# A change to a kernel

A Trainium2 kernel in Tile. Each change is traced through the code before it is run; then its result is given, and at the end why.

## The inputs

From the reference program:

~~~python
D_MODEL = 1024
BATCH = 1
SEQ = 1024
DEPTH = 1
ATTN_HEAD_DIM = 64
ATTN_HEADS = D_MODEL // ATTN_HEAD_DIM
ATTN_KV_HEADS = ATTN_HEADS // 4
ATTN_GROUP = ATTN_HEADS // ATTN_KV_HEADS
WINDOW = 128
MLSTM_HEADS = 8
MLSTM_V_DIM = D_MODEL // MLSTM_HEADS
MLSTM_QK_DIM = MLSTM_V_DIM // 2
MLSTM_CHUNK = 64
CONV_WIDTH = 4
GATE_SOFTCAP = 15.0
D_FF = ((8 * D_MODEL // 3 + 127) // 128) * 128
FFN_RESIDUAL_WEIGHT = 0.5
NORM_EPS = 1e-6
SZ_AQ = ATTN_HEADS * ATTN_HEAD_DIM
SZ_AK = ATTN_KV_HEADS * ATTN_HEAD_DIM
SZ_AV = ATTN_KV_HEADS * ATTN_HEAD_DIM
SZ_MQ = MLSTM_HEADS * MLSTM_QK_DIM
SZ_MK = MLSTM_HEADS * MLSTM_QK_DIM
SZ_MV = MLSTM_HEADS * MLSTM_V_DIM
SZ_MO = MLSTM_HEADS * MLSTM_V_DIM
SZ_MI = MLSTM_HEADS
SZ_MF = MLSTM_HEADS
SZ_GATES = 2 * D_MODEL
F_OFFSET = SPLIT_POINTS[7]
IN_WIDTH = SPLIT_POINTS[8] + SZ_GATES
kernel_name = "hybrid_swa_mlstm_macaron_block"
_drawn_inputs = setup_inputs
def setup_inputs(seed: int = 0) -> dict:
    key = jax.random.key(seed)
    ks = jax.random.split(key, 24)
    f32 = jnp.float32
    def dense(k, fan_in, fan_out):
        return jax.random.normal(k, (DEPTH, fan_in, fan_out), f32) * fan_in ** -0.5
    def gain(k, shape):
        return 1.0 + 0.05 * jax.random.normal(k, shape, f32)
    b_in = 0.02 * jax.random.normal(ks[7], (DEPTH, IN_WIDTH), f32)
    f_bias = jnp.linspace(3.0, 6.0, MLSTM_HEADS, dtype=f32)
    b_in = b_in.at[:, F_OFFSET:F_OFFSET + SZ_MF].add(f_bias)
    return {
        "x": jax.random.normal(ks[0], (BATCH, SEQ, D_MODEL), f32),
        "ffn1_norm": gain(ks[1], (DEPTH, D_MODEL)),
        "ffn1_w_gate": dense(ks[2], D_MODEL, D_FF),
        "ffn1_w_up": dense(ks[3], D_MODEL, D_FF),
        "ffn1_w_down": dense(ks[4], D_FF, D_MODEL),
        "mix_norm": gain(ks[5], (DEPTH, D_MODEL)),
        "w_in": dense(ks[6], D_MODEL, IN_WIDTH),
        "b_in": b_in,
        "attn_sinks": 0.5 * jax.random.normal(ks[8], (DEPTH, ATTN_HEADS), f32),
        "mlstm_conv": jax.random.normal(ks[9], (DEPTH, CONV_WIDTH, SZ_MQ + SZ_MK), f32) * CONV_WIDTH ** -0.5,
        "mlstm_head_norm": gain(ks[10], (DEPTH, MLSTM_HEADS, MLSTM_V_DIM)),
        "w_proj_attn": dense(ks[11], SZ_AQ, D_MODEL),
        "w_proj_mlstm": dense(ks[12], SZ_MV, D_MODEL),
        "w_out": dense(ks[13], D_MODEL, D_MODEL),
        "ffn2_norm": gain(ks[14], (DEPTH, D_MODEL)),
        "ffn2_w_gate": dense(ks[15], D_MODEL, D_FF),
        "ffn2_w_up": dense(ks[16], D_MODEL, D_FF),
        "ffn2_w_down": dense(ks[17], D_FF, D_MODEL),
        "final_norm": gain(ks[18], (D_MODEL,)),
    }
def setup_inputs(seed=0):
    import zlib
    import numpy as np
    out = dict(_drawn_inputs(seed))
    spreads = {}
    factors = {'attn_sinks': 23.659, 'mlstm_head_norm': 4.208, 'ffn2_norm': 3.009}
    for name, (base, spread) in spreads.items():
        noise = np.random.default_rng([zlib.crc32(name.encode()), seed]).standard_normal(out[name].shape)
        drawn = base * np.exp(spread * noise) if base else spread * noise
        out[name] = __import__('jax').numpy.asarray(drawn.astype(out[name].dtype))
    for name, factor in factors.items():
        out[name] = (out[name] * factor).astype(out[name].dtype)
    return out
~~~

## The kernel

This version passes the check below. Parts that the changes do not touch are left out, as marked.

~~~python
from contextlib import ExitStack
import numpy as np
import concourse.bacc as bacc
import concourse.bass as bass
import concourse.tile as tile
from concourse import mybir
from concourse._compat import with_exitstack
from concourse.bass_utils import run_bass_kernel_spmd
F32 = mybir.dt.float32
R32 = mybir.dt.float32r
AF = mybir.ActivationFunctionType
OP = mybir.AluOpType
AX = mybir.AxisListType
PSUM = bass.MemoryType.PSUM
D = 1024
KT = D // 128
# ... lines 17 to 27 stand in the diff
EPS = 1e-6
NEG = -1e30
NF = 42
AV_K = (slice(0, 3), slice(3, 6), slice(6, 8))
ATT_US = 1.4
BUB = 2
GATE_US = 3.9
# ... lines 35 to 37 left out
LM_US = 2.0
G1_FILL = (range(0, 1), range(1, 3), range(3, 5), range(5, 8))
ATT_FILL = (range(0, 4), range(4, 8))
T_AQ, T_AK, T_MQ, T_MK, T_MO, T_G = 0, 8, 10, 14, 18, 26
class Weights:
    def __init__(self, nc, pool):
        self.nc, self.pool = nc, pool
# ... lines 45 to 53 stand in the diff
            raw = self.pool.tile([128, UNIT], F32, name="wraw", bufs=2)
            v = raw[:, :a * b].rearrange("p (a b) -> p a b", b=b)
            self.nc.sync.dma_start(v, src)
# ... lines 57 to 63 stand in the diff
            a, b = v.shape[1:]
            hi = self.pool.tile([128, UNIT], R32, name="whi", bufs=4)
            hv = hi[:, :a * b].rearrange("p (a b) -> p a b", b=b)
            self.nc.scalar.activation(hv, v, AF.Copy)
# ... lines 68 to 74 stand in the diff
            a, b = v.shape[1:]
            lo = self.pool.tile([128, UNIT], R32, name="wlo", bufs=4)
            lv = lo[:, :a * b].rearrange("p (a b) -> p a b", b=b)
            (self.nc.gpsimd if self.on_pool else self.nc.vector).tensor_sub(lv, v, hv.bitcast(F32))
            self.parts[self.whole] = (hv, lv)
            self.whole += 1
            self.load_to(self.whole + 2)
    def mid(self):
        self.split_to(self.split)
    def get(self, key, ahead=2):
        i = self.next
        assert self.plan[i][0] == key, (self.plan[i][0], key)
        self.next += 1
        self.split_to(i + ahead)
        self.hi_to(i + 1 + ahead)
        return self.parts.pop(i)
@with_exitstack
def layer(ctx, tc, I, out):
    nc = tc.nc
    ctx.enter_context(tc.manual_schedule())
    consts = ctx.enter_context(tc.tile_pool(name="consts", bufs=1))
    slots = ctx.enter_context(tc.tile_pool(name="slots", bufs=1))
# ... lines 97 to 106 stand in the diff
        for k in range(2):
            W.plan.append((("mv", t, k), I["wmv"][t, k]))
    def plan_mix():
        for k in range(3):
            W.plan.append((("av", k), I["wav"][:, AV_K[k]]))
        for p in range(2):
            plan_tile(T_AK + p)
# ... lines 114 to 118 left out
        for d in range(KT):
            W.plan.append((("pa", d), I["wpa"][d]))
        plan_tile(T_MO), plan_tile(T_MO + 1)
        plan_tile(T_MQ + 1), plan_tile(T_MK + 1), plan_mv(1)
        for t in range(4):
            if t < 3:
                plan_tile(T_MO + 2 * t + 2), plan_tile(T_MO + 2 * t + 3)
            for j in G1_FILL[t]:
                plan_tile(T_G + 8 + j)
            if t < 2:
                plan_tile(T_MQ + t + 2), plan_tile(T_MK + t + 2), plan_mv(t + 2)
# ... lines 130 to 140 stand in the diff
    nc.scalar.dma_start(gains, I["gains"])
    mean = const("mean", [128, 2])
    nc.vector.memset(mean, 1.0 / D)
    mhalf = const("mhalf", [128, 8])
    nc.vector.memset(mhalf, -0.5)
    ident = const("ident", [128, 128])
    iot = slots.tile([128, 16 * HS], F32, name="s2")
# ... lines 148 to 150 left out
    xd = dram.tile([2, 128, KT, HS], F32, name="xd")
    late = {}
    def late_consts(pool):
        t = pool.tile([128, HS], F32, name="nsq", bufs=nbufs(pool))
        j0, j1 = t[:, :256], t[:, 256:]
        nc.gpsimd.iota(j0, pattern=[[1, 256]], base=0, channel_multiplier=-1, allow_small_or_imprecise_dtypes=True)
        def cc(name, shape, dt=F32):
            return const(name, [128] + shape, dt)
        binf = cc("binf", [NF])
        nc.scalar.dma_start(binf, I["binf"])
        bav = cc("bav", [272])
        nc.scalar.dma_start(bav, bass.AP(tensor=I["bav"].tensor, offset=I["bav"].offset, ap=[[0, 128], [1, 272]]))
        sink = cc("sink", [16])
        nc.scalar.dma_start(sink, bass.AP(tensor=I["sinks"].tensor, offset=I["sinks"].offset, ap=[[0, 128], [1, 16]]))
        conv = cc("conv", [8, 4])
        nc.scalar.dma_start(conv, I["conv"])
        hgain = cc("hgain", [8])
        nc.scalar.dma_start(hgain, I["hgain"])
        yield
        bhalf = cc("bhalf", [NF])
        nc.vector.tensor_scalar(bhalf, binf, 0.5, None, op0=OP.mult)
        identr = cc("identr", [128], R32)
        amask = cc("amask", [2, 256])
        lmask = cc("lmask", [128], R32)
        selr = cc("selr", [8], R32)
        self_ = cc("self", [8])
        nc.vector.tensor_copy(identr, ident)
        nc.vector.tensor_scalar(lmask, j0[:, :128], 0.0, NEG, op0=OP.is_lt, op1=OP.mult)
        yield
        nc.vector.tensor_scalar(j1, j0, 0.0, None, op0=OP.is_gt)
        nc.vector.scalar_tensor_tensor(j1, j0, 128.0, j1, op0=OP.is_le, op1=OP.mult)
        nc.vector.tensor_scalar(amask[:, 0], j1, -1.0, -NEG, op0=OP.add, op1=OP.mult)
# ... lines 183 to 191 left out
        psel = cc("psel", [4, 2, 64], R32)
# ... lines 193 to 197 left out
        nc.vector.tensor_reduce(gmask, ident[:, :32].rearrange("p (c h) -> p c h", c=4), axis=AX.X, op=OP.add)
# ... lines 199 to 203 left out
        kh = dram.tile([128, 4, 2, 128], F32, name="kh")
        vh = dram.tile([128, 4, 128], F32, name="vh")
# ... lines 206 to 208 left out
    def temp(p, dt=F32):
        return p.tile([128, HS], dt, name="nsq", bufs=nbufs(p))
    two = []
    wide = []
    bg = []
    def pump():
        for g in list(bg):
            try:
                next(g)
            except StopIteration:
                bg.remove(g)
    def drain():
        while bg:
            pump()
    def stats(pool, acc, x, first, eng=nc.vector):
        sq = pool.tile([128, HS], F32, name="nsq", bufs=nbufs(pool))[:, :x.shape[-1]]
        nc.scalar.activation(acc if first else sq, x, AF.Square)
        if not first:
            eng.tensor_add(acc, acc, sq)
    def rstd_of(pool, psum, acc, n=4):
        ps = psum.tile([128, n, 2], F32, name="mm")
# ... lines 230 to 237 left out
        ps = psum.tile([128, 128 * n], F32, name="mm")
# ... lines 239 to 243 left out
    def rstd_task(pool, psum, acc, dst, wait):
        for _ in range(wait):
# ... lines 246 to 250 left out
    def norm(pool, psum, xs, which, H, acc=None, eng=nc.vector):
        if acc is None:
            acc = temp(pool) if pool in wide else pool.tile([128, HS], F32, name="nacc", bufs=nbufs(pool) // 2)
            for k in range(KT):
                stats(pool, acc, xs(k), k == 0, eng)
                yield
        for _ in range(3):
            yield
        for r in rstd_of(pool, psum, [acc]):
            yield
        prev = None
        for k in range(KT + 1):
            if k < KT:
                t = pool.tile([128, HS], F32, name="nsq", bufs=nbufs(pool))
                nc.vector.scalar_tensor_tensor(t, xs(k), gains[:, which, k:k + 1], r, op0=OP.mult, op1=OP.mult)
                nc.scalar.activation(H[:, k, 0], t, AF.Copy)
            if prev is not None:
# ... lines 268 to 270 left out
    def slot(i, shape, dt=R32):
        return slots.tile([128] + shape, dt, name=f"s{i}")
    def mm3(ps, hi, lo, xh, xl, first, last):
        nc.tensor.matmul(ps, hi, xh, start=first, stop=False)
        nc.tensor.matmul(ps, hi, xl, start=False, stop=False)
        nc.tensor.matmul(ps, lo, xh, start=False, stop=last)
    def operands():
        t = [slot(i, [KT, 2, HS]) for i in range(3)]
        own = {}
        def of(p):
            if p == 3:
                return lambda k, i: own[k][i]
            i, k0 = {1: (0, 0), 2: (0, 4), 6: (1, 0), 7: (1, 4), 4: (2, 0), 5: (2, 4)}[p]
            return lambda k, i_=None: t[i][:, k0 + k, i_]
        return {p: of(p) for p in PRODUCTS}, own
    def parted(x, hi, lo):
        nc.scalar.activation(hi, x, AF.Copy)
        nc.vector.tensor_sub(lo, x, hi.bitcast(F32))
    def mixed(pool, X, which, r, op, own):
        def late(k):
            t = ts.pop(k)
            nc.vector.tensor_sub(op[6](k, 1), X[k][0], op[6](k, 0).bitcast(F32))
            nc.vector.tensor_sub(op[7](k, 1), t, op[7](k, 0).bitcast(F32))
            nc.vector.tensor_sub(X[4 + k][0], X[4 + k][0], X[k][0])
        ts = {}
        for k in range(4):
            for i in (4 + k, k):
                nc.vector.scalar_tensor_tensor(X[i][1], X[i][1], gains[:, which, i:i + 1], r, op0=OP.mult, op1=OP.mult)
            yield
            ts[k] = temp(pool)
            nc.vector.tensor_sub(ts[k], X[4 + k][1], X[k][1])
            nc.scalar.activation(op[7](k, 0), ts[k], AF.Copy)
            nc.vector.tensor_sub(X[k][1], X[k][1], X[k][0])
            nc.vector.tensor_add(X[k][0], X[k][0], ts[k])
            nc.scalar.activation(op[6](k, 0), X[k][0], AF.Copy)
# ... lines 306 to 312 left out
        for p, m, h in ((4, 4, 0), (5, 0, 1)):
            for k in range(4):
                parted(X[m + k][h], op[p](k, 0), op[p](k, 1))
                if k % 2:
                    yield p if k == 3 else None
        for k in range(4):
            own[k] = [temp(pool, R32) for _ in range(2)]
# ... lines 320 to 331 stand in the diff
                nc.sync.dma_start(t.rearrange("p (w x) -> p w x", w=2),
                                  gu[s + S2 * m, :, :, 4 * half:4 * half + 4].rearrange("p w k c -> p w (k c)"))
                raw[s, m, half] = t
        def split(s, p):
            if s == S2:
                return
            src = raw[s, *{1: (0, 0), 2: (0, 1), 6: "S2", 7: (0, 0), 4: (1, 1), 5: (1, 0), 3: (0, 1)}[p]]
            hi = wpool.tile([128, UNIT], R32, name="whi", bufs=4)
            lo = wpool.tile([128, UNIT], R32, name="wlo", bufs=4)
            parted(src, hi, lo)
            parts[s, p] = [t.rearrange("p (w k c) -> p w k c", w=2, k=4) for t in (hi, lo)]
        def sum_of(s, i):
            if s == S2:
                return
            if i == 2:
                raw[s, *"S2"] = pool.tile([128, UNIT], F32, name="wr", bufs=4)
            a11, a12, a21, a22, s2 = (raw.get(k) for k in ((s, 0, 0), (s, 0, 1), (s, 1, 0), (s, 1, 1), (s, *"S2")))
            f, o, x, y = {3: (nc.vector.tensor_sub, a11, a11, a21), 2: (nc.vector.tensor_sub, s2, a22, a11),
# ... lines 350 to 391 stand in the diff
                    sum_of(s, {1: 3, 2: 2, 6: 1, 7: 4}[p])
                if p == 3 and s + 1 < LEAD:
                    sum_of(s + 1, 3)
                    sum_of(s + 1, 2)
                if p in (7, 4, 5):
# ... lines 397 to 403 stand in the diff
        for s in range(1, 3):
# ... lines 405 to 423 stand in the diff
            if done == 4:
                load(0, 1, 0), load(0, 1, 1)
            elif done == 6:
                load(0, 0, 1)
            elif done == 8:
                load(0, 0, 0), load(1, 0, 0)
                sum_of(0, 3), sum_of(0, 2)
            return nxt
        for _ in range(2):
            prepare()
        ready = {1, 2}
        for j, (s, p) in enumerate(order):
            while p not in ready:
                ready.add(next(lead))
            nxt = None
            for w in range(2):
                for _ in group(s, p, w):
                    if w == 0 and j:
                        nxt = prepare()
                    elif nxt:
                        behind(*nxt)
                for _ in range(2 - w):
                    ready.add(next(lead, None))
                pump()
# ... lines 448 to 533 stand in the diff
        wide.append(pool)
        for _ in range(SHIFT):
            ps = psum.tile([128, HS], F32, name="mm")
            for b in range(WARM):
                nc.tensor.matmul(ps[:, 128 * b:128 * b + 128], ident, ident, start=True, stop=True)
        op, own = operands()
        X = [[None, None] for k in range(KT)]
        def loadx(k, h):
            X[k][h] = temp(pool)
            nc.sync.dma_start(X[k][h], I["x"][h, :, k])
        def lead():
            yield
            yield
            for r in rstd_of(pool, psum, acc[1:]):
                yield
            yield from mixed(pool, X, 0, r, op, own)
            bg.append(late_consts(pool))
        for k in range(KT):
            loadx(k, 0)
        f1 = ffn(1, pool, psum, op, gd, X, loadx, lead(), lambda d, p: done1(d, p))
        next(f1)
        for k in range(KT):
            loadx(k, 1)
        acc = [temp(pool) for h in range(2)]
        for k in range(KT):
            stats(pool, acc[0], X[k][0], k == 0)
        rs = rstd_of(pool, psum, acc[:1])
        next(rs)
        next(f1)
        for k in range(4):
            stats(pool, acc[1], X[k][1], k == 0)
        for r in rs:
            pass
        for k in range(KT + 1):
            o = op[1 + k // 4] if k < KT else None
            if k < KT:
                nc.vector.scalar_tensor_tensor(X[k][0], X[k][0], gains[:, 0, k:k + 1], r, op0=OP.mult, op1=OP.mult)
                nc.scalar.activation(o(k % 4, 0), X[k][0], AF.Copy)
            if k:
                j, o = k - 1, op[1 + (k - 1) // 4]
                nc.vector.tensor_sub(o(j % 4, 1), X[j][0], o(j % 4, 0).bitcast(F32))
            if k % 2 and k < KT:
                stats(pool, acc[1], X[4 + k // 2][1], False)
        Hm = []
        def done1(d, p):
            h = p[0] // HS
# ... lines 580 to 586 stand in the diff
                    bg.append(norm(pool, psum, lambda k: X[k][0], 1, Hm[0], acc=Hm[1]))
        for _ in f1:
            pass
        drain()
        Hcur = Hm[0]
    (binf, bav, sink, conv, hgain, bhalf, identr, amask, lmask, selr, psel, gmask, gsel, gselT, kh, vh) = (
# ... lines 593 to 595 left out
    pool = c2.enter_context(tc.tile_pool(name="mix", bufs=1, reuse_waits="tile"))
    psum = c2.enter_context(tc.tile_pool(name="psm", bufs=3, space=PSUM, reuse_waits="tile"))
    def mc(name, shape, dt=F32):
        return pool.tile([128] + shape, dt, name=name)
    m0 = pool.tile([128, KT, HS], F32, name="m0", bufs=1)
    hist = mc("hist", [8, 3])
    nc.gpsimd.memset(hist, 0.0)
    C = mc("C", [4, 2, 130])
    nc.gpsimd.memset(C, 0.0)
    GR = mc("GR", [HS], R32)
# ... lines 606 to 608 left out
    cols = mc("cols", [3, 4, 8])
    decc = mc("decc", [4, 4])
    def gemm(key, src, ev):
        hi, lo = W.get(key)
        ps = psum.tile([128, HS], F32, name="mm")
        for k in range(KT):
            mm3(ps, hi[:, k], lo[:, k], src[:, k, 0], src[:, k, 1], k == 0, k == KT - 1)
            if k == 3:
                W.mid()
# ... lines 618 to 621 left out
        if later:
            deferred.append(later)
    deferred = []
    def mix(hf, sH, sO, sQ, H, m0):
        queue = []
        state = {"cur": None, "debt": 0.0}
        def step():
            if state["cur"] is None:
                if not queue:
                    return None
                key, g = queue.pop(0)
                state["cur"] = (key, g)
            try:
                t = next(state["cur"][1])
                while t and deferred:
                    deferred.pop(0)()
                pump()
                return t
            except StopIteration:
                done.add(state["cur"][0])
                state["cur"] = None
                return 0.0
        done = set()
        def fill(us):
            state["debt"] += us
            while state["debt"] > 0:
                t = step()
                if t is None:
# ... lines 650 to 658 left out
        def add(key, g):
            queue.append((key, g))
# ... lines 661 to 690 left out
        def av_task():
            parts = [W.get(("av", k), ahead=2 if k < 2 else 1) for k in range(3)]
            pb = {}
            for b in range(4):
# ... lines 695 to 699 left out
                for c, k in ks:
                    if k == 0:
                        pb[c] = psum.tile([128, 272], F32, name="mm")
                    ps = pb[c]
                    hi, lo = parts[k // 3]
                    hi, lo = hi[:, k % 3], lo[:, k % 3]
# ... lines 706 to 719 left out
        def mv_task(t, V):
# ... lines 721 to 723 left out
            parts = [W.get(("mv", t, k)) for k in range(2)]
            nc.gpsimd.memset(V[:, :, :, 128:], 1.0)
            for b in range(4):
                ps = psum.tile([128, 256], F32, name="mm")
                for k in range(KT):
                    hi, lo = parts[k // 4]
                    hi, lo = hi[:, k % 4], lo[:, k % 4]
# ... lines 731 to 738 left out
        def ev_conv(kind, t, dst):
# ... lines 740 to 742 left out
            def ev(ps):
# ... lines 744 to 750 left out
                def later():
                    th = z[:, :HS]
# ... lines 753 to 837 left out
        def attn_rounds(xp, ap, blocks, gate, Ob):
            st = {}
            def scores(i):
# ... lines 841 to 843 left out
                for j in range(4):
                    q = QS[:, s, j, 128 * n:128 * n + 128]
                    nc.tensor.matmul(ps[:, j], q, K[:, s, 0, 128 * n:128 * n + 256], start=j % 2 == 0, stop=False,
                                     skip_group_check=True)
                    nc.tensor.matmul(ps[:, j], q, K[:, s, 1, 128 * n:128 * n + 256], start=False, stop=j % 2 == 1,
                                     skip_group_check=True)
# ... lines 850 to 869 left out
            def scale(i):
# ... lines 871 to 921 left out
            for i in range(N + 4):
                def at(k, *fs):
# ... lines 924 to 951 left out
        def lm_weights(xp, lp, t):
            q, k, V = lm[t]
            def bank(shape):
# ... lines 955 to 987 left out
        def lm_state(xp, lp, t):
            q, k, V = lm[t]
            Wt, qw, kw = wts[t]
            def bank(shape):
# ... lines 992 to 996 left out
            for c in range(4):
                first = hf == 0 and c == 0
                last = hf == 1 and c == 3
# ... lines 1000 to 1006 left out
                for h in range(2):
                    nc.tensor.matmul(pn[:, h], Wt[:, h, c], V[:, c, h], start=first and h == 0, stop=h == 1,
                                     skip_group_check=True)
# ... lines 1010 to 1023 left out
            dn = y[:, :, :, 128]
# ... lines 1025 to 1076 left out
        with ExitStack() as ca:
# ... lines 1078 to 1097 left out
            W.on_pool = True
            fill(1.3)
            for _ in range(GATE_N):
                next(gate)
# ... lines 1102 to 1108 left out
        for d in range(KT):
            add(("pa", d), gemm(("pa", d), O, ev_pa(d)))
        HM = slot(sQ, [KT, 2, HS])
        with ExitStack() as cl:
# ... lines 1113 to 1115 left out
            def alloc_mg():
                mg.append(slot(sO, [16, HS], F32))
                yield 0.0
            add("mg", alloc_mg())
            wts = {}
            def run(*gens):
                gens = list(gens)
                while gens:
                    for g in list(gens):
                        try:
                            next(g)
# ... lines 1127 to 1129 left out
            def add_mo(t):
                for hd in (2 * t, 2 * t + 1):
                    add(("mo", hd), gemm(("in", T_MO + hd), H,
# ... lines 1133 to 1136 left out
            for t in range(4):
                if t < 3:
                    add_mo(t + 1)
                for j in G1_FILL[t]:
                    add(("g1", j), gemm(("in", T_G + 8 + j), H,
                                        lambda ps, j=j: ev_tanh(T_G + 8 + j, mg[0][:, 8 + j])(ps)))
                gens = [lm_state(xp, lp, t)]
                if t < 3:
                    gens.append(lm_weights(xp, lp, t + 1))
                run(*gens)
            ensure(*[("g1", j) for j in range(8)])
        MG = slot(sH, [KT, 2, HS])
        def ev_pm(d):
            def ev(ps):
                t = mg[0][:, 8 + d]
                nc.vector.scalar_tensor_tensor(t, t, 1.0, ps, op0=OP.add, op1=OP.mult)
                nc.vector.scalar_tensor_tensor(t, t, 0.5, m0[:, d], op0=OP.mult, op1=OP.add)
                nc.scalar.activation(MG[:, d, 0], t, AF.Copy)
                nc.vector.tensor_sub(MG[:, d, 1], t, MG[:, d, 0].bitcast(F32))
            return ev
        for d in range(KT):
# ... lines 1158 to 1164 stand in the diff
        xb = pool.tile([128, KT, HS], F32, name="m0", bufs=1)
        for k in range(KT):
            nc.sync.dma_start(xb[:, k], xd[1, :, k])
        Hcur = slot(1, [KT, 2, HS])
        bg.append(norm(op, psum, lambda k: xb[:, k], 1, Hcur))
        xr = {}
        def xload(d):
# ... lines 1172 to 1174 left out
        def ev_res(d):
            def ev(ps):
                nc.vector.scalar_tensor_tensor(xr[d], ps, 0.5, xr[d], op0=OP.mult, op1=OP.add)
                nc.sync.dma_start(xd[0, :, d], xr[d])
            return ev
        xload(0)
        for d in range(KT):
            xload(d + 1)
            for _ in gemm(("wo", d), MG, ev_res(d)):
# ... lines 1184 to 1190 stand in the diff
    wide.append(pool)
    X = [[None, None] for k in range(KT)]
    def loadx(k, h):
        X[k][h] = temp(pool)
        nc.sync.dma_start(X[k][h], xd[h, :, k])
    t0 = slot(0, [KT, 2, HS])
    acc = [temp(pool) for h in range(2)]
    r0 = []
    def early():
        yield
        for k in range(KT):
            stats(pool, acc[0], X[k][0], k == 0)
            yield
        yield
        for r in rstd_of(pool, psum, acc[:1]):
            yield
        for k in range(KT):
            nc.vector.scalar_tensor_tensor(X[k][0], X[k][0], gains[:, 2, k:k + 1], r, op0=OP.mult, op1=OP.mult)
            parted(X[k][0], t0[:, k, 0], t0[:, k, 1])
            yield
    op, own = {}, {}
    def lead2():
        yield
        yield
        for r in rstd_of(pool, psum, acc[1:]):
            yield
        yield from mixed(pool, X, 2, r, op, own)
    for k in range(KT):
        loadx(k, 0)
    bg.append(early())
    loadx(0, 1)
    f2 = ffn(2, pool, psum, op, gd, X, loadx, lead2(), lambda d, p: done2(d, p))
    for d in range(KT):
        hi, lo = W.get(("wo", d))
        if d >= KT - 2:
            next(f2)
        if d < KT - 1:
            loadx(d + 1, 1)
        ps = psum.tile([128, HS], F32, name="mm")
        for k in range(KT):
            mm3(ps, hi[:, k], lo[:, k], MG[:, k, 0], MG[:, k, 1], k == 0, k == KT - 1)
            if k == 3:
                W.mid()
            if k in (2, 5):
                pump()
        x = X[d][1]
        nc.vector.scalar_tensor_tensor(x, ps, 0.5, x, op0=OP.mult, op1=OP.add)
        nc.sync.dma_start(xd[1, :, d], x)
        stats(pool, acc[1], x, d == 0)
        pump()
    drain()
    t = [t0, slot(1, [KT, 2, HS]), slot(2, [KT, 2, HS])]
    def operand(p):
        if p == 3:
            return lambda k, i: own[k][i]
        i, k0 = {1: (0, 0), 2: (0, 4), 6: (1, 0), 7: (1, 4), 4: (2, 0), 5: (2, 4)}[p]
        return lambda k, x: t[i][:, k0 + k, x]
    op.update({p: operand(p) for p in PRODUCTS})
    fa = {}
    end = QUARTERS[1]
    def final(p):
        for _ in range(0 if p == end else 2):
            yield
        for r in rstd_of(pool, psum, fa[p], p[1] // 128):
            yield
        h, c = p[0] // HS, slice(p[0] % HS, p[0] % HS + p[1])
        for k in range(KT):
            x = X[k][h][:, c]
            if p != HALVES[0]:
                (nc.gpsimd if k % 4 == 1 else nc.vector).tensor_mul(x, x, r)
            else:
                nc.vector.scalar_tensor_tensor(x, x, gains[:, 3, k:k + 1], r, op0=OP.mult, op1=OP.mult)
            nc.sync.dma_start(out[h, :, k, c], x)
# ... lines 1264 to 1283 stand in the diff
    drain()
def _lay_out(i):
    c = np.ascontiguousarray
    r = {}
    r["x"] = c(i["x"][0].T.reshape(KT, 128, 2, HS).transpose(2, 1, 0, 3))
    for n in (1, 2):
        g = i[f"ffn{n}_w_gate"][0].reshape(KT, 128, FT, 128)
        u = i[f"ffn{n}_w_up"][0].reshape(KT, 128, FT, 128)
        r[f"gu{n}"] = c(np.stack([g, u], 0).transpose(3, 2, 0, 1, 4))
        r[f"dn{n}"] = c(i[f"ffn{n}_w_down"][0].reshape(FT, 128, KT, 128).transpose(2, 1, 0, 3))
# ... lines 1294 to 1298 left out
    at = np.cumsum([0, 1024, 256, 256, 512, 512, 1024, 1024, 8, 8, 2048])
    part = {n: slice(at[j], at[j + 1]) for j, n in enumerate(("aq", "ak", "av", "mq", "mk", "mv", "mo", "mi", "mf", "g"))}
    heads = [(2 * p + s) * 4 + j for p in range(2) for j in range(4) for s in range(2)]
    perm = np.concatenate([np.arange(64) + 64 * h for h in heads])
    fcols = np.concatenate([at[0] + perm] + [np.arange(part[n].start, part[n].stop) for n in ("ak", "mq", "mk", "mo", "g")])
    r["win"] = c(w[:, fcols].reshape(KT, 128, NF, 128).transpose(2, 1, 0, 3))
    r["binf"] = per_part(b[fcols])
    tcols = np.concatenate([np.arange(part[n].start, part[n].stop) for n in ("av", "mi", "mf")])
    r["wav"] = c(w[:, tcols].reshape(KT, 128, 272).transpose(1, 0, 2))
    r["bav"] = c(b[tcols])
    r["wmv"] = c(w[:, part["mv"]].reshape(2, 4, 128, 4, 256).transpose(3, 0, 2, 1, 4))
    r["bmv"] = c(b[part["mv"]])
# ... lines 1311 to 1316 left out
def kernel(**inputs):
    arrays = _lay_out({n: np.asarray(v) for n, v in inputs.items()})
    nc = bacc.Bacc("TRN2", target_bir_lowering=False, num_devices=1)
    I = {n: nc.dram_tensor(n, a.shape, mybir.dt.from_np(a.dtype), kind="ExternalInput").ap() for n, a in arrays.items()}
    out = nc.dram_tensor("out_0_dram", (2, 128, KT, HS), F32, kind="ExternalOutput").ap()
    with tile.TileContext(nc) as tc:
        layer(tc, I, out)
    r = run_bass_kernel_spmd(nc, [arrays], core_ids=[0])
    y = np.asarray(r.results[0]["out_0_dram"])
    return np.ascontiguousarray(y.transpose(2, 1, 0, 3).reshape(D, S).T.reshape(1, S, D))
~~~

## The check

Each version is built for the chip and then run in the instruction-level simulator with its race detector on. The run must end, and the outputs must be finite and agree with the reference within bounds. A version can fail by a data race, a semaphore race, a deadlock, NaN or inf, wrong values, a read of memory that it has not written, or a refusal by the build. The simulator fills memory that was never written with NaN and refuses most reads of bytes that still belong to an earlier tile. Tile gives a tile its slot at its first write; tiles of one tag take their slots in the order in which the code first writes them, while other ready work may be reordered; a deadlock over slots is found when the kernel is built.

## Change 1, to the kernel above

~~~diff
--- before.py
+++ after.py
@@ -17,11 +17,10 @@
 S = 1024
 HS = S // 2
 FT = 2816 // 128
-CHUNK = 4
 HALVES = ((0, HS), (HS, HS))
 QUARTERS = ((HS, HS // 2), (HS + HS // 2, HS // 2))
 UNIT = D
-CHUNKS = [(0, FT % CHUNK)] + [(f, CHUNK) for f in range(FT % CHUNK, FT, CHUNK)]
+DOWN = ((0, 4), (4, 4), (8, 3))
 RING = 24
 PRODUCTS = (1, 2, 6, 7, 4, 5, 3)
 LEAD = 4
@@ -45,9 +44,8 @@
         self.plan, self.raw, self.parts = [], {}, {}
         self.loaded = self.split = self.whole = self.next = 0
         self.on_pool = False
-        self.limit = None
     def load_to(self, n):
-        n = min(n, len(self.plan) if self.limit is None else self.limit)
+        n = min(n, len(self.plan))
         while self.loaded < n:
             key, src = self.plan[self.loaded]
             a, b = src.shape[1:]
@@ -57,7 +55,7 @@
             self.raw[self.loaded] = v
             self.loaded += 1
     def hi_to(self, n):
-        n = min(n, len(self.plan) if self.limit is None else self.limit)
+        n = min(n, len(self.plan))
         self.load_to(n)
         while self.split < n:
             v = self.raw.pop(self.split)
@@ -68,7 +66,7 @@
             self.parts[self.split] = (hv, v)
             self.split += 1
     def split_to(self, n):
-        n = min(n, len(self.plan) if self.limit is None else self.limit)
+        n = min(n, len(self.plan))
         self.hi_to(n)
         while self.whole < n:
             hv, v = self.parts[self.whole]
@@ -97,10 +95,6 @@
     wpool = ctx.enter_context(tc.tile_pool(name="wpool", bufs=1))
     dram = ctx.enter_context(tc.tile_pool(name="dram", bufs=1, space=bass.MemoryType.DRAM))
     W = Weights(nc, wpool)
-    def plan_ffn(n):
-        for c, (f0, G) in enumerate(CHUNKS):
-            for d in [d for _ in range(2 if c == len(CHUNKS) - 1 else 1) for d in range(0, KT, 2)]:
-                W.plan.append(((n, "dn", f0, d), I[f"dn{n}"][d:d + 2, :, f0:f0 + G].rearrange("d p f c -> p d (f c)")))
     def plan_tile(t):
         W.plan.append((("in", t), I["win"][t]))
     def plan_mv(t):
@@ -130,11 +124,8 @@
         for w in ("pm", "wo"):
             for d in range(KT):
                 W.plan.append(((w, d), I["w" + w][d]))
-    plan_ffn(1)
     plan_mix()
     plan_mix()
-    W.limit = len(W.plan)
-    plan_ffn(2)
     def const(name, shape, dt=F32):
         return consts.tile(shape, dt, name=name)
     gains = const("gains", [128, 4, KT])
@@ -320,12 +311,12 @@
             parted(X[4 + k][1], *own[k])
             if k % 2:
                 yield 3 if k == 3 else None
-    def gate_up(n, pool, psum, op, gd, lead, tail):
+    def gate_up(n, pool, psum, op, gd, lead, tail, ahead):
         gu, S2 = I[f"gu{n}"], FT // 2
         raw, parts, st = {}, {}, {}
         def load(s, m, half):
             if s < S2:
-                if (m, half) == (0, 0) if s not in ahead else s in (0, 3):
+                if (m, half) == (0, 0) if s not in early else s in (0, 3):
                     t = wpool.tile([128, UNIT], F32, name="wraw", bufs=2)
                 else:
                     t = pool.tile([128, UNIT], F32, name="wr", bufs=4)
@@ -350,42 +341,55 @@
                           1: (nc.vector.tensor_add, a21, a21, a22), 4: (nc.vector.tensor_sub, a12, a12, s2)}[i]
             f(o, x, y)
         def product(s, p, w, first):
-            key = {1: "A", 2: "A", 6: "C", 7: "C", 4: "C", 5: "B", 3: "B"}[p]
+            key = {2: 1, 3: 5}.get(p, p)
             if first:
-                st[s, key, w] = psum.tile([128, HS], F32, name="mm")
-            ps = st[s, key, w]
+                st["ps", s, key, w] = psum.tile([128, HS], F32, name="mm")
+            ps = st["ps", s, key, w]
             hi, lo = (t[:, w] for t in parts[s, p])
             for k in range(4):
                 for j, (a, x) in enumerate(((hi, 0), (hi, 1), (lo, 0))):
                     nc.tensor.matmul(ps, a[:, k], op[p](k, x), start=first and k == 0 and j == 0, stop=k == 3 and j == 2,
                                      skip_group_check=not first)
             return ps
-        def gated(s, m, half, z, w, src):
+        def gated(s, m, half, z, w):
             if w == 0:
-                st["th"] = temp(pool)
-                nc.scalar.activation(st["th"], z[0], AF.Tanh, scale=0.5)
+                st["g", s, m, half] = t = temp(pool)
+                nc.scalar.activation(t, z[0], AF.Tanh, scale=0.5)
             else:
-                th = st.pop("th")
-                nc.vector.scalar_tensor_tensor(th, th, 1.0, z[0], op0=OP.add, op1=OP.mult)
-                nc.vector.tensor_mul(th, th, z[1])
-                nc.sync.dma_start(gd[s + S2 * m, :, half * HS:(half + 1) * HS], th)
+                t = st["g", s, m, half]
+                nc.vector.scalar_tensor_tensor(t, t, 1.0, z[0], op0=OP.add, op1=OP.mult)
+                nc.vector.scalar_tensor_tensor(t, t, 0.25, z[1], op0=OP.mult, op1=OP.mult)
+        def paired(s):
+            (a, b), (c, d) = ([st.pop(("g", s, m, h)) for h in range(2)] for m in range(2))
+            f = nc.vector.tensor_sub
+            for p, x, sub in ((3, d, (f, d, d, b)), (2, c, (f, b, b, a)), (1, a, (nc.vector.tensor_add, a, a, d)),
+                              (7, d, (f, c, c, a)), (5, b, None), (6, a, None), (4, c, None)):
+                part = [temp(pool, R32) for _ in range(2)]
+                parted(x, *part)
+                for i in range(2):
+                    nc.sync.dma_start(gd[PRODUCTS.index(p), s, :, i], part[i].bitcast(F32))
+                yield
+                if sub:
+                    sub[0](*sub[1:])
+                    yield
         def group(s, p, w):
-            ps = product(s, p, w, p in (1, 6, 5))
+            ps = product(s, p, w, p not in (2, 3))
             yield
             if p == 1:
-                st[s, "s1", w] = t = temp(pool)
+                st[s, 1, w] = t = temp(pool)
                 nc.scalar.activation(t, ps, AF.Copy)
             elif p == 2:
                 st[s, "z", w] = ps
-                gated(s, 0, 0, [st.get((s, "z", v)) for v in range(2)], w, p)
+                gated(s, 0, 0, [st.get((s, "z", v)) for v in range(2)], w)
             elif p in (6, 7):
-                st[s, f"u{p}", w] = t = temp(pool)
-                nc.vector.tensor_add(t, ps, st[s, "s1", w])
+                st[s, p, w] = t = temp(pool)
+                nc.vector.tensor_add(t, ps, st[s, {6: 1, 7: 6}[p], w])
             else:
-                key, m, half = {4: ("s1", 1, 0), 5: ("u7", 1, 1), 3: ("u6", 0, 1)}[p]
-                z = st[s, key, w]
-                nc.vector.tensor_add(z, ps, z)
-                gated(s, m, half, [st[s, key, v] for v in range(2)], w, p)
+                key, to, m, half = {4: (7, 1, 1, 0), 5: (7, 7, 1, 1), 3: (6, 6, 0, 1)}[p]
+                nc.vector.tensor_add(st[s, to, w], ps, st[s, key, w])
+                gated(s, m, half, [st[s, to, v] for v in range(2)], w)
+                if p == 3 and w:
+                    bg.append(paired(s))
         def behind(s, p):
             if s < S2 and not (s < LEAD and p < 3):
                 if p in (1, 2, 6, 7):
@@ -397,7 +401,7 @@
                     load(s + 1, *{7: (0, 1), 4: (1, 0), 5: (1, 1)}[p])
                 if (p == 2) if s >= LEAD else (p == 7 and s + 2 <= LEAD):
                     load(s + 1 if p == 2 else s + 2, 0, 0)
-        ahead = set(range(LEAD))
+        early = set(range(LEAD))
         for h in range(2):
             load(0, 0, h)
         yield
@@ -405,19 +409,26 @@
             for h in range(2):
                 load(s, 0, h)
         order = [(s, p) for s in range(LEAD) for p in (1, 2)]
-        order += [(s, p) for s in range(S2) for p in PRODUCTS if s >= LEAD or p not in (1, 2)]
+        for s in range(S2):
+            for p in (6, 7, 4, 5, 3):
+                if p == 3 and LEAD <= s + 1 < S2:
+                    order.append((s + 1, 1))
+                order.append((s, p))
+            if LEAD <= s + 1 < S2:
+                order.append((s + 1, 2))
         rest = iter(order)
         for _ in range(2):
             split(*next(rest))
         for h in range(2):
             load(3, 0, h)
-        ahead.clear()
+        early.clear()
         yield
         done = 2
         def prepare():
             nonlocal done
             nxt = next(rest, None)
             if nxt is None:
+                ahead()
                 return
             split(*nxt)
             done += 1
@@ -448,86 +459,131 @@
             if s == S2 - 1:
                 tail(p)
     def ffn(n, pool, psum, op, gd, X, loadx, lead, done):
-        chunk = {}
-        def fetch(c):
-            f0, G = CHUNKS[c]
-            t = slot(c % 3, [4, 2, S])
-            chunk[c] = t
-            src = []
-            pieces = [(i, h) for h in range(2) for i in range(G)]
-            for j in range(len(pieces) + 2):
-                if j < len(pieces):
-                    i, h = pieces[j]
-                    src.append(temp(pool))
-                    nc.sync.dma_start(src[-1], gd[f0 + i, :, h * HS:(h + 1) * HS])
-                if j >= 2:
-                    i, h = pieces[j - 2]
-                    parted(src[j - 2], t[:, i, 0, h * HS:(h + 1) * HS], t[:, i, 1, h * HS:(h + 1) * HS])
-                yield
+        steps = [(c, p) for c in range(len(DOWN)) for p in PRODUCTS]
+        units = [(c, p, j) for c, p in steps for j in range(2)]
+        last = len(DOWN) - 1
+        raw, two_sum, parts, moving, u = {}, {}, {}, {}, {}
+        ready = 0
+        def load(c, i):
+            s0, a = DOWN[c]
+            flat = slot(i, [16 * HS], F32)
+            for m in range(2):
+                for h in range(2):
+                    t = flat[:, (2 * m + h) * 4 * a * 128:][:, :4 * a * 128]
+                    f = FT // 2 * h + s0
+                    nc.sync.dma_start(t.rearrange("p (d x) -> p d x", d=4),
+                                      I[f"dn{n}"][m::2, :, f:f + a].rearrange("d p f c -> p d (f c)"))
+                    raw[c, m, h] = t
+        def fetch(i):
+            if i < len(steps):
+                c, p = steps[i]
+                s0, a = DOWN[c]
+                t = moving["buf"][:, i % 2, :a]
+                nc.gpsimd.dma_start(t, gd[PRODUCTS.index(p), s0:s0 + a].rearrange("s p i t -> p s i t"))
+                moving[i] = t
+        def sum_of(c, j, i):
+            w = 256 * DOWN[c][1]
+            a, b, d, e = (raw[c, m, h][:, w * j:w * j + w] for m in range(2) for h in range(2))
+            if i == 2:
+                two_sum[c, j] = pool.tile([128, UNIT], F32, name="wr", bufs=4)[:, :w]
+            t = two_sum.get((c, j))
+            f, o, x, y = {3: (nc.vector.tensor_sub, a, a, d), 2: (nc.vector.tensor_sub, t, e, a),
+                          1: (nc.vector.tensor_add, d, d, e), 4: (nc.vector.tensor_sub, b, b, t)}[i]
+            f(o, x, y)
+        def prepare():
+            nonlocal ready
+            if ready == len(units):
+                if n == 1:
+                    W.split_to(min(W.split + 1, 2))
+                return
+            c, p, j = units[ready]
+            w = 256 * DOWN[c][1]
+            if p == 6:
+                src = two_sum[c, j]
+            else:
+                src = raw[c, *{1: (0, 0), 2: (0, 1), 7: (0, 0), 4: (1, 1), 5: (1, 0), 3: (0, 1)}[p]][:, w * j:w * j + w]
+            hi = wpool.tile([128, UNIT], R32, name="whi", bufs=4)
+            lo = wpool.tile([128, UNIT], R32, name="wlo", bufs=4)
+            parted(src, hi[:, :w], lo[:, :w])
+            parts[ready] = [t[:, :w].rearrange("p (d f c) -> p d f c", d=2, c=128) for t in (hi, lo)]
+            ready += 1
+            return {1: (c, j, 3), 2: (c, j, 2), 6: (c, j, 1), 7: (c, j, 4)}.get(p)
         def tail(p):
-            if p in (2, 7, 5):
-                bg.append(fetch((2, 7, 5).index(p)))
-            if p == 4:
-                W.limit = len(W.plan) if n == 2 else W.limit
-                W.load_to(W.next + 1)
+            if p == 2:
+                load(0, 0)
+            elif p == 7:
+                moving["buf"] = slot(1, [2, 4, 2, HS])
+                fetch(0)
+                fetch(1)
             elif p == 5:
-                W.split_to(W.next + 1)
-            elif p == 3:
-                W.split_to(W.next + 2)
-        g = gate_up(n, pool, psum, op, gd, lead, tail)
-        yield from g
-        drain()
-        for j in range(2):
-            loadx(j // 2, j % 2)
-        at = 2
-        def down(c, d, p, unit, hold=True):
-            f0, G = CHUNKS[c]
-            hi, lo = (u[:, d % 2] for u in unit)
-            ps = psum.tile([128, p[1]], F32, name="mm")
-            for i in range(G):
-                x = chunk[c][:, i, :, p[0]:p[0] + p[1]]
-                w = slice(128 * i, 128 * i + 128)
-                mm3(ps, hi[:, w], lo[:, w], x[:, 0], x[:, 1], i == 0, i == G - 1)
-            x = X[d][p[0] // HS][:, p[0] % HS:p[0] % HS + p[1]]
-            nc.vector.scalar_tensor_tensor(x, ps, 0.25, x, op0=OP.mult, op1=OP.add)
-        last = len(CHUNKS) - 1
-        for c, (f0, G) in enumerate(CHUNKS):
-            if 0 < c < last - 1:
-                bg.append(fetch(c + 2))
-            W.on_pool = c == last and n == 2
-            if c < last:
-                for d in range(KT):
-                    if d % 2 == 0:
-                        unit = W.get((n, "dn", f0, d))
-                    for h in range(2):
-                        if at < 16:
-                            loadx(at // 2, at % 2)
-                            at += 1
-                        down(c, d, HALVES[h], unit)
-                        W.mid()
+                load(1, 2)
+        def ahead():
+            t = prepare()
+            if t:
+                sum_of(*t)
+        yield from gate_up(n, pool, psum, op, gd, lead, tail, ahead)
+        for d in range(0, KT, 2):
+            loadx(d, 0)
+        bank = {}
+        def times(i, t, dp, c):
+            key = (dp, {2: 1, 3: 5}.get(steps[i][1], steps[i][1]))
+            first = steps[i][1] not in (2, 3)
+            if first:
+                bank[key] = psum.tile([128, HS], F32, name="mm")
+            ps = bank[key][:, c]
+            hi, lo = (x[:, dp % 2] for x in parts[2 * i + dp // 2])
+            a = hi.shape[1]
+            for f in range(a):
+                for q, (wt, x) in enumerate(((hi, 0), (hi, 1), (lo, 0))):
+                    nc.tensor.matmul(ps, wt[:, f], t[:, f, x, c], start=first and f == 0 and q == 0,
+                                     stop=f == a - 1 and q == 2, skip_group_check=not first)
+            return ps
+        for i, (c, p) in enumerate(steps):
+            if i:
+                fetch(i + 1)
+            if i == 2:
+                for d in range(0, KT, 2):
+                    loadx(d, 1)
+            elif i in (3, 4):
+                for d in range(1, KT, 2):
+                    loadx(d, i - 3)
+            if (c, p) == (1, 1):
+                load(2, 0)
+            if (c, p) == (last, 1) and n == 1:
+                W.load_to(2)
+            end = c == last
+            spans = [HALVES[0 if p in (2, 4) else 1]]
+            if end and n == 2 and p == 3:
+                spans = QUARTERS
+            for span in spans:
+                for dp in range(4):
+                    cols = slice(span[0] % HS, span[0] % HS + span[1])
+                    ps = times(i, moving[i], dp, cols)
+                    if dp % 2 == 0 and span[0] != QUARTERS[1][0]:
+                        t = prepare()
+                    elif dp % 2 and t:
+                        sum_of(*t)
+                        t = None
+                    add = nc.vector.tensor_add
+                    if p == 1:
+                        u[dp] = temp(pool)
+                        nc.scalar.activation(u[dp], ps, AF.Copy)
+                    elif p in (6, 7):
+                        if p == 7:
+                            add(X[2 * dp][1], X[2 * dp][1], u[dp])
+                        add(u[dp], ps, u[dp])
+                    else:
+                        d, h = {2: (0, 0), 4: (1, 0), 5: (1, 1), 3: (0, 1)}[p]
+                        x = X[2 * dp + d][h]
+                        if p in (4, 5):
+                            add(x, x, u[dp])
+                        add(x[:, cols], ps, x[:, cols])
+                        if end:
+                            done(2 * dp + d, span)
+                    pump()
+                    if end:
                         pump()
-                drain()
-                continue
-            for p in HALVES:
-                quarter = {}
-                for d in range(KT):
-                    if d % 2 == 0:
-                        unit = W.get((n, "dn", f0, d))
-                    if n == 2 and p == HALVES[1] and d >= KT // 2:
-                        quarter[d] = unit
-                        continue
-                    down(c, d, p, unit)
-                    W.mid()
-                    done(d, p)
-                    pump()
-                    pump()
-                for q in QUARTERS if quarter else ():
-                    for d, unit in quarter.items():
-                        down(c, d, q, unit)
-                        done(d, q)
-                        pump()
-                        pump()
-    gd = dram.tile([FT, 128, S], F32, name="gd")
+    gd = dram.tile([len(PRODUCTS), FT // 2, 128, 2, HS], F32, name="gd")
     with ExitStack() as c1:
         pool = c1.enter_context(tc.tile_pool(name="ffn1", bufs=1, reuse_waits="tile"))
         psum = c1.enter_context(tc.tile_pool(name="ps1", bufs=8, space=PSUM, reuse_waits="tile"))
@@ -580,7 +636,7 @@
             nc.sync.dma_start(xd[h, :, d], X[d][h])
             if h == 0:
                 if d == 0:
-                    Hm.append(slot(0, [KT, 2, HS]))
+                    Hm.append(slot(2, [KT, 2, HS]))
                     Hm.append(temp(pool))
                 stats(pool, Hm[1], X[d][0], d == 0)
                 if d == KT - 1:
@@ -1158,7 +1214,7 @@
             add(("pm", d), gemm(("pm", d), HM, ev_pm(d)))
         ensure(("pm", KT - 1))
         return MG
-    MG = mix(0, 0, 1, 2, Hcur, m0)
+    MG = mix(0, 2, 1, 0, Hcur, m0)
     with ExitStack() as c3:
         op = c3.enter_context(tc.tile_pool(name="res", bufs=1, reuse_waits="tile"))
         two.append(op)
@@ -1184,7 +1240,7 @@
                 pump()
         drain()
     m0 = pool.tile([128, KT, HS], F32, name="m0", bufs=1)
-    MG = mix(1, 1, 0, 2, Hcur, m0)
+    MG = mix(1, 1, 2, 0, Hcur, m0)
     c2.close()
     pool = ctx.enter_context(tc.tile_pool(name="ffn2", bufs=1, reuse_waits="tile"))
     psum = ctx.enter_context(tc.tile_pool(name="ps2", bufs=8, space=PSUM, reuse_waits="tile"))
@@ -1264,20 +1320,21 @@
             yield
     def done2(d, p):
         h = p[0] // HS
-        if d == 0:
-            fa[h] = temp(pool)
         own = slice(p[0] - h * HS, p[0] - h * HS + p[1])
         x = X[d][h][:, own]
-        if p == end and d == KT - 1:
+        first = d == h and p in HALVES
+        if first:
+            fa[h] = temp(pool)
+        if p == end and d == KT - 2:
             sq = temp(pool)[:, :p[1]]
             stats(pool, sq, x, True)
             fa[p] = [fa[h][:, own], sq]
         else:
-            stats(pool, fa[h][:, own], x, d == 0)
+            stats(pool, fa[h][:, own], x, first)
             fa[p] = [fa[h][:, own]]
         if h == 1:
             nc.scalar.activation(x, x, AF.Copy, scale=gains[:, 3, d:d + 1])
-        if d == KT - 1:
+        if d == (KT - 1 if h == 0 else KT - 2) and p != HALVES[1]:
             bg.append(final(p))
     for _ in f2:
         pass
~~~

### Trace

1. The diff, hunk by hunk.
 - Constants: `CHUNKS` goes; `DOWN = ((0, 4), (4, 4), (8, 3))` comes, covering 11 pairs of f-tiles.
 - `Weights`: `limit` goes; `plan_ffn` goes, so the plan holds the two mixes only.
 - `gate_up`: an `ahead` callback, and the old set is renamed `early`. PSUM keys change. `gated` keeps its result in an "nsq" temp under `st["g", s, m, half]`. `paired` writes seven operands to `gd`. The product order changes.
 - `ffn`: the down projection becomes seven products over slots s0, s1, s2, tags "wr", "whi", "wlo", and PSUM tag "mm".
 - `gd`: shape becomes [7, 11, 128, 2, 512].
 - `Hm` moves to slot 2; both `mix` calls permute the slots.
 - `done2`: first and last d change with the new completion order.

2. Weights. Does anything still use `limit` or a "dn" key? The printed uses are all removed, and `ffn` now reads `I[f"dn{n}"]` directly. For n = 1, `W.load_to(2)` and `W.split_to(min(W.split + 1, 2))` prefetch the first two mix units. Closed on the printed lines.

3. Algebra of the operands. `sum_of` gives a = A11-A21, t = A22-a, d = A21+A22, b = A12-t, none emitted before a product that needs the old value (1→3, 2→2, 6→1, 7→4). `paired` starts with a, b, c, d = B11, B12, B21, B22. It sends 3 = B22, then d = B22-B12; 2 = B21, then b = B12-B11; 1 = B11, then a = B11+d, which is B22-b; 7 = d, then c = B21-a; 5 = b, 6 = a, 4 = c. The sign of 4 is flipped, so the additions are right: C21 = P1+P6+P7+P4. In the bank of 5, product 3 accumulates, so C12 = u(1+6) + (P5+P3). These agree.

4. Scale. `gated` now computes (tanh+1)·z0, then ·0.25·z1, and the down projection adds without 0.25. The factor is kept. For p = 2 both z tiles are in PSUM, but each `scalar_tensor_tensor` reads one of them beside the SBUF t. The Trainium skill's PSUM page allows one PSUM tensor input per VectorE instruction, so both are legal.

5. DMA shapes and dtype. `gd[PRODUCTS.index(p), s, :, i]` is [128, 512], written from an F32 bitcast. `fetch` reads it into an R32 buffer through `nc.gpsimd.dma_start`. The skill's DMA page ties casts, a float32r destination among them, to the GpSimd queue, so this is the legal queue. Slot 1 as [2, 4, 2, 512] is 8192 elements; `load` uses four pieces of 4·4·128 = 2048, also 8192. Both fit 32 KiB.

6. Slot handover. In the last s = 10, `tail(2)` refills s0 after the last product 1 or 2; `tail(7)` refills s1 after 6 and 7; `tail(5)` refills s2 after 4 and 5. The removed `drain()` leaves `paired(10)` in `bg`, but its s = 10 data is first fetched for step 14, at i = 13, after four pumps or more per step. About eleven yields are used up by then. Closed by `pump()` in the dp loop.

7. PSUM. In the down loop four banks stay open from step 1 to 2 and from 5 to 3, out of `bufs=8`. Each product otherwise opens and evacuates its own four. `rstd_of` finds free ones. No fault.

8. Question: does the ring of "nsq" temps still hold everything live? Products 1 and 2 for s = 0..3 run first (`LEAD = 4`).
 - `st[s, 1, w] = t = temp(pool)`: two per s, 8 after the lead. The old code held these too.
 - `st["g", s, m, half] = t = temp(pool)`: one per s at p = 2, now kept until `paired(s)`; 4 after the lead. The old `st.pop("th")` freed each at w = 1.
 - `own[k] = [temp(pool, R32) for _ in range(2)]`: 8, read by product 3 up to (10, 3).
 After the lead that is 20.

9. Continue with s = 0. (0, 6) makes `st[0, 6, w]`: 22. (0, 7) makes `st[0, 7, w]`: 24. (0, 4) writes `st[0, 1, w]` in place, then `gated(0, 1, 0, ...)` at w = 0 calls `temp(pool)` again: the 25th. Which of the 24 could be released before it?
 - `st[0, 1, *]` are read by this very `gated`.
 - `st[0, 7, *]` are read at (0, 5), whose own `gated` needs a temp written after this one.
 - `st[0, 6, *]` wait for (0, 3).
 - `st[1..3, 1, *]` wait for later s.
 - The four g tiles wait for `paired`, appended only at `p == 3 and w`.
 - The eight `own` tiles wait for product 3.
 None can go first.

10. Is `own` really written by then? `lead` is advanced `range(2 - w)` times, three per product: 24 over the lead and 30 before (0, 4). The printed part of `lead` takes two yields, a few for `rstd_of`, one or two per k in `mixed`, and six for `parted` groups. Part of `mixed` and `rstd_of` is left out, yet about 24 nexts suffice, so `own` is complete. Its X inputs are then dead. In the first FFN `late_consts` may add one more "nsq" tile.

11. How many slots has the tag? `nbufs` is left out; `RING = 24` and `wide.append(pool)` point to 24. Could it be more? Per partition: slots 3·32 = 96 KiB; "wraw" 8, "whi" 16, "wlo" 16; "wr" 16; together 152 KiB. Constants shown: amask 2048, psel 2048, bav 1088, three 512-byte tiles (ident, identr, lmask) and smaller ones bring about 7.5 KiB. With 24 temps of 2 KiB the sum is 152 + 48 + 7.5 = 207.5 KiB. In bytes: 155648 + 49152 + about 7600 = 212400, against about 208 KiB = 212992 usable by the SBUF page. A 25th temp adds 2048 bytes and passes that limit. So 24 is the ceiling.

12. Would reordering help? The first writes of one tag keep code order, and no already placed tile can be released without the 25th being written. The wait therefore closes on itself on every schedule. The old code at the same place held 8 + 8 + 2 + 2 + 1 = 21.

13. `done2`, briefly. For h = 0 the products 2 then 4 deliver d = 0, 2, 4, 6, then 1, 3, 5, 7, so `first` at d = 0 and the end at d = 7 fit. For h = 1, product 5 delivers odd d from 1, and product 3 by quarters delivers even d, ending at KT - 2. `fa[1]` is created at d = 1. This is consistent.

14. Weighing. Arithmetic, DMA legality, slots and PSUM hold up. The g tiles kept over the lead raise the live "nsq" tiles to 25 at (0, 4), w = 0, against a ring of 24; this is met while building, before any value exists. The remaining doubt is the unseen `nbufs`, which the space sum bounds. The forecast is a slot deadlock reported by the build.

Verdict before the run: it deadlocks (chance of passing: 14 in 100).

### Result

The version deadlocked.

~~~text
DeadlockException: Deadlock detected!
Tile wr_845 (needed by I-846, InstDMACopy from kernel.py::323) is waiting for a slot of tag 'wr' (without tag= or offset=, a tile's tag is its name) of pool 'ffn1' (bufs=4); all of that tag's slots are held by wr_596, wr_648, wr_704, wr_753.
Tile nsq_778 (needed by I-779, InstActivation from kernel.py::357) is waiting for a slot of tag 'nsq' (without tag= or offset=, a tile's tag is its name) of pool 'ffn1' (bufs=24); all of that tag's slots are held by nsq_305, nsq_320, nsq_346, nsq_390, nsq_413, nsq_437, nsq_488, nsq_508, nsq_532, nsq_572, nsq_600, nsq_622, nsq_628, nsq_629, nsq_632, nsq_633, nsq_652, nsq_653, nsq_656, nsq_657, nsq_677, nsq_706, nsq_734, nsq_755.
If the tiles on a line above must be live at the same time, raise bufs= for their tag or give some of them another tag.
  line 1379, in kernel: with tile.TileContext(nc) as tc:
~~~

## Trying a fix

Step 9 found this fault. `nsq_778`, wanted by the ACT instruction at line 357, is the 25th tile against `bufs=24`: eight `st[s, 1, w]`, four g tiles, eight `own`, four of products 6 and 7. `wr_845` at line 323 only queues behind it.

~~~diff
--- before.py
+++ after.py
@@ -360,5 +360,10 @@
                 nc.vector.scalar_tensor_tensor(t, t, 1.0, z[0], op0=OP.add, op1=OP.mult)
                 nc.vector.scalar_tensor_tensor(t, t, 0.25, z[1], op0=OP.mult, op1=OP.mult)
+                if s < LEAD and (m, half) == (0, 0):
+                    nc.sync.dma_start(parked[s], st.pop(("g", s, m, half)))
         def paired(s):
+            if s < LEAD:
+                st["g", s, 0, 0] = temp(pool)
+                nc.sync.dma_start(st["g", s, 0, 0], parked[s])
             (a, b), (c, d) = ([st.pop(("g", s, m, h)) for h in range(2)] for m in range(2))
             f = nc.vector.tensor_sub
@@ -585,4 +590,5 @@
                         pump()
     gd = dram.tile([len(PRODUCTS), FT // 2, 128, 2, HS], F32, name="gd")
+    parked = dram.tile([LEAD, 128, HS], F32, name="parked")
     with ExitStack() as c1:
         pool = c1.enter_context(tc.tile_pool(name="ffn1", bufs=1, reuse_waits="tile"))
~~~

Parking the four lead g tiles in DRAM leaves 21 "nsq" tiles at (0, 4). The next peak is the fifth pump of `paired(0)`, in (1, 7): six `st[s, 1, w]`, eight `own`, four of products 6 and 7, four g and two parts make exactly 24. The down loop holds 16 X and four u, plus statistics temps whose number in `rstd_of` is not printed. That thin margin and the never-simulated down projection are the risks; a pass is likelier than not. Chance of passing: 64 in 100.

The patched version passed the check.

The run confirms that parking the four lead g tiles removes the slot wait, that the "wr" wait went with it, and that the down projection passes in the simulator; the patched version was not run on a chip. The patch cures the fault for the check. It gives up keeping those tiles in SBUF: each takes a DRAM write and a reload. The run does not measure the peak of 24. No other place needs mending.

## Why change 1 failed

The message shows the wait: a tile needs a slot of its tag, and all of that tag's slots are held. Such a wait closes on itself when no holder can be released until the waiting tile, or a tile of the same tag that is first written after it, has been written. A holder's later reader that needs neither may still run first and free the slot, where other ready work may be reordered.

Before the change, `st.pop("th")` let each gated tile go as soon as it was stored to `gd`, so the lead carried none of them. The change keeps each until `paired(s)`, appended only at `p == 3 and w`.

On a chip. The build stops while the instructions are being ordered, so no program exists and nothing reaches a chip.

The trace in hindsight. Steps 8, 9 and 12 decided it. Step 11 rested on a guess, since `nbufs` is left out and the constants were summed only roughly; the message settles it with bufs=24. Step 10 relied on partly left-out `mixed` and `rstd_of`; the eight ids nsq_628 to nsq_657 settle that `own` was in place. The possible extra `late_consts` tile of step 10 does not appear among the holders. The trace did not foresee the "wr" line, and the pass without any edit to "wr" bears out that it was a consequence. The trace named no second fault, and the run of the patched version showed none.

To carry over. When a change keeps a temporary until a later consumer instead of releasing it at once, count the live tiles of its tag at its widest point (here just after the lead, at (0, 4)), including those parked in its slots for later steps, against `bufs`; then count again at the next peak, with the repair in place.
